# A change to a kernel

A Trainium2 kernel in Tile. Each change is traced through the code before it is run; then its result is given, and at the end why.

## The inputs

From the reference program:

~~~python
D_MODEL = 2048
BATCH = 1
SEQ = 256
DEPTH = 1
N_BRANCH = 4
BR_WIDTH = 512
LRU_BLOCKS = 8
LRU_BLOCK = BR_WIDTH // LRU_BLOCKS
LRU_CONV = 4
LRU_C = 8.0
ATT_GROUPS = ((128, 1), (512, 4), (2048, 16))
ATT_HEADS_PER_GROUP = 4
ATT_HEAD_DIM = BR_WIDTH // ATT_HEADS_PER_GROUP
ATT_HEADS = len(ATT_GROUPS) * ATT_HEADS_PER_GROUP
ATT_QKV = ATT_HEADS * ATT_HEAD_DIM
ATT_SPAN = 128
N_BUCKETS = 32
MAX_DISTANCE = 2048
NEG_INF = -1e30
RWKV_HEAD = 64
RWKV_HEADS = BR_WIDTH // RWKV_HEAD
DECAY_RANK = 64
ICLR_RANK = 64
RWKV_GN_EPS = 64e-5
RWKV_SHIFT_W = 3 * BR_WIDTH + DECAY_RANK + ICLR_RANK
CONF_KERNEL = 31
LN_EPS = 1e-5
ALPHA = (2.0 * DEPTH) ** 0.25
BETA = (8.0 * DEPTH) ** -0.25
IN_SPLITS = (
    BR_WIDTH, BR_WIDTH,
    ATT_QKV, ATT_QKV, ATT_QKV, BR_WIDTH,
    BR_WIDTH, BR_WIDTH, BR_WIDTH, DECAY_RANK, ICLR_RANK, BR_WIDTH,
    BR_WIDTH, BR_WIDTH, BR_WIDTH,
    N_BRANCH * D_MODEL,
)
D_IN = sum(IN_SPLITS)
_first_inputs = setup_inputs
~~~

The reference program's inputs, by name, type and shape:

~~~text
x: float32 [1, 256, 2048]
att_rel_bias: float32 [32, 12]
w_in: float32 [1, 2048, 18048]
b_in: float32 [1, 18048]
lru_conv_w: float32 [1, 4, 512]
lru_conv_b: float32 [1, 512]
lru_gate_a_w: float32 [1, 8, 64, 64]
lru_gate_a_b: float32 [1, 512]
lru_gate_x_w: float32 [1, 8, 64, 64]
lru_gate_x_b: float32 [1, 512]
lru_lambda: float32 [1, 512]
rwkv_mu: float32 [1, 1664]
rwkv_w0: float32 [1, 512]
rwkv_w_up: float32 [1, 64, 512]
rwkv_a0: float32 [1, 512]
rwkv_a_up: float32 [1, 64, 512]
rwkv_k_k: float32 [1, 512]
rwkv_k_a: float32 [1, 512]
rwkv_r_k: float32 [1, 8, 64]
rwkv_gn_g: float32 [1, 512]
rwkv_gn_b: float32 [1, 512]
conf_dw_w: float32 [1, 31, 512]
conf_dw_b: float32 [1, 512]
conf_ln_g: float32 [1, 512]
conf_ln_b: float32 [1, 512]
w_br: float32 [1, 4, 512, 2048]
w_out: float32 [1, 2048, 2048]
ln_g: float32 [1, 2048]
ln_b: float32 [1, 2048]
~~~

## The kernel

This version passes the check below.

~~~python
import math
from collections import deque
from contextlib import ExitStack
import numpy as np
import concourse.bass as bass
import concourse.tile as tile
from concourse import mybir
from concourse._compat import with_exitstack
F32 = mybir.dt.float32
F32R = mybir.dt.float32r
AF = mybir.ActivationFunctionType
ALU = mybir.AluOpType
AX = mybir.AxisListType
PSUM = bass.MemoryType.PSUM
DRAM = bass.MemoryType.DRAM
P = 128
T = 256
DM = 2048
KT = DM // P
KP = 2
BW = 512
NJ = BW // P
CH = 64
NCH = T // CH
ALPHA = 2.0 ** 0.25
DECAY = math.exp(-0.5)
NEG = -1e30
LRU_C = 8.0
AHEAD = 400
C_AX, C_AG, C_Q, C_K, C_V, C_BG = 0, 512, 1024, 2560, 4096, 5632
C_R, C_CK, C_CV, C_WA, C_CG = 6144, 6656, 7168, 7680, 7808
C_DV, C_DL, C_DG, C_M = 8320, 8832, 9344, 9856
PK_CONV, PK_CONVB, PK_GAB, PK_GXB, PK_LAM, PK_W0, PK_A0, PK_KK, PK_KA, PK_RK = 0, 4, 5, 6, 7, 8, 9, 10, 11, 12
PK_GNG, PK_GNB, PK_DWB, PK_CG, PK_CB, PK_DW = 13, 14, 15, 16, 17, 18
N_PK = 49
CS_ID, CS_MASK, CS_SCAN, CS_HS, CS_BLK, CS_ONE, CS_X0 = 0, 128, 256, 512, 544, 672, 800
N_CS = 1312
DISTANCES = ((127, 1, 129), (3, 4, 64), (15, 16, 16))
N_HOT = 209
ONE_PASS = ((0, 512),), ((0, 512), (512, 256), (768, 256))
TWO_PASS = ((1536, 512), (1024, 512), (512, 512)), ((1536, 512), (1024, 512))
class Paced:
    def __init__(self, tc, engine):
        self.tc, self.engine, self.side = tc, engine, False
    def __getattr__(self, name):
        f = getattr(self.engine, name)
        def call(*a, **k):
            ins = f(*a, **k)
            if self.side:
                self.tc.keep_in_program_order(ins)
            return ins
        return call
@with_exitstack
def tile_hybrid(
    ctx, tc, x, x_t, w_in, b_col, b_row, pk, mu, gate_a, gate_x, w_up, rel, w_br, w_out, ln_g, ln_b,
    cst, bsel, hot, out,
):
    nc = tc.nc
    S, G, PE = nc.scalar, nc.gpsimd, nc.tensor
    V = Paced(tc, nc.vector)
    cp = ctx.enter_context(tc.tile_pool(name="cp", bufs=1))
    ap = ctx.enter_context(tc.tile_pool(name="ap", bufs=1))
    rp = ctx.enter_context(tc.tile_pool(name="rp", bufs=1))
    wp = ctx.enter_context(tc.tile_pool(name="wp", bufs=1))
    xp = ctx.enter_context(tc.tile_pool(name="xp", bufs=1))
    bp = ctx.enter_context(tc.tile_pool(name="bp", bufs=1))
    pss = ctx.enter_context(tc.tile_pool(name="pss", bufs=4, space=PSUM))
    psb = ctx.enter_context(tc.tile_pool(name="psb", bufs=4, space=PSUM))
    dp = ctx.enter_context(tc.tile_pool(name="dp", bufs=1, space=DRAM))
    def big(tag, bufs, name, dt=F32):
        pool = ap if tag in ("mx4", "tt") else xp if tag in ("yh", "yl") else bp
        return pool.tile([P, NJ, T], dt, tag=tag, name=name, bufs=bufs)
    def tt(name, dt=F32):
        return big("tt", 5, name, dt)
    def rk(name, dt=F32):
        return big("rk", 12, name, dt)
    def ra(name, shape, dt=F32):
        return bp.tile(shape, dt, tag="ra", name=name, bufs=6)
    def bank(name):
        return psb.tile([P, 512], F32, tag="pb", name=name)
    zero = ra("zero", [P, 512], mybir.dt.bfloat16)
    V.memset(zero, 0.0)
    idle = psb.tile([P, 512], F32, tag="pb", name="idle")
    for _ in range(9):
        PE.matmul(idle, zero[:, 0:P], zero, start=True, stop=True)
    x2 = xp.tile([P, KT, 2, T], F32R, tag="x2", name="x2")
    xh, xl = x2[:, :, 0, :], x2[:, :, 1, :]
    xr = x_t.rearrange("(k p) t -> p k t", p=P)
    def load(t, src):
        tc.keep_in_program_order(nc.sync.dma_start(t, src))
    def load_x(k, n):
        xs = rk("xs")[:, 0:n, :]
        load(xs, xr[:, k : k + n, :])
        return xs
    def split_x(xs, k, n):
        V.tensor_copy(xh[:, k : k + n, :], xs)
        V.tensor_tensor(xl[:, k : k + n, :], xs, xh[:, k : k + n, :].bitcast(F32), op=ALU.subtract)
    bc = cp.tile([P, 141], F32, name="bc")
    cs = cp.tile([P, CS_BLK], F32, name="cs")
    sums = cp.tile([P, CS_X0 - CS_BLK], F32R, name="sums")
    pkt = cp.tile([P, NJ, N_PK], F32, name="pkt")
    mut = cp.tile([P, 13], F32, name="mut")
    upt = cp.tile([P, BW], F32, name="upt")
    bd = []
    def load_parameters():
        for _ in range(4):
            yield pause()
        load(bc, b_col)
        load(mut, mu)
        yield pause()
        load(pkt, pk)
        yield pause()
        load(upt, w_up)
        yield pause()
        load(cs, cst[:, 0:CS_BLK])
        t = rk("sums_f").rearrange("p a b -> p (a b)")[:, 0 : CS_X0 - CS_BLK]
        load(t, cst[:, CS_BLK:CS_X0])
        V.tensor_copy(sums, t)
        yield pause()
        blocks = rk("blocks")
        V.memset(blocks, 0.0)
        bd.extend((blocks[:, :, 0:P], blocks[:, :, P:T]))
        for t, src in zip(bd, (gate_a, gate_x)):
            s4 = src.rearrange("(j e) i o -> i j e o", e=2)
            load(t[0:64, :, 0:64], s4[:, :, 0, :])
            load(t[64:128, :, 64:128], s4[:, :, 1, :])
            yield pause()
    ident = cs[:, CS_ID : CS_ID + P]
    mask = cs[:, CS_MASK : CS_MASK + P]
    blk = sums[:, 0:P]
    ones = sums[:, P : 2 * P]
    scanm = cs[:, CS_SCAN : CS_SCAN + T]
    hsel = cs[:, CS_HS : CS_HS + 32]
    eps_ln = cp.tile([P, 1], F32, name="eps_ln")
    V.memset(eps_ln, 1e-5)
    eps_gn = cp.tile([P, 1], F32, name="eps_gn")
    V.memset(eps_gn, 64e-5)
    def col(i, j):
        return pkt[:, j, i : i + 1]
    def bcol(c):
        return bc[:, c // P : c // P + 1]
    side = deque()
    credit = [0.0]
    def pump(budget):
        V.side = True
        credit[0] = min(credit[0], 0.0) + budget
        while side and credit[0] > 0:
            try:
                cost = next(side[0])
                credit[0] -= cost
            except StopIteration:
                side.popleft()
        V.side = False
    def pause():
        credit[0] = 0.0
        return 1.0
    def drain():
        pump(1e12)
    def fetch(src, c0, n, k, nk, queue=None):
        if nk == 1:
            raw = rk("raw1").rearrange("p a b -> p (a b)")[:, 0:n].rearrange("p (k n) -> p k n", k=1)
        else:
            raw = rp.tile([P, nk, n], F32, tag="raw", name="raw", bufs=4)
        ins = (queue or nc.sync).dma_start(raw, src[:, k : k + nk, c0 : c0 + n])
        if queue:
            tc.keep_in_program_order(ins)
        return raw
    def split(src, c0, n, k, nk, raw=None):
        raw = raw or fetch(src, c0, n, k, nk)
        h = wp.tile([P, nk, n], F32R, tag="wh", name="wh", bufs=3)
        l = wp.tile([P, nk, n], F32R, tag="wl", name="wl", bufs=3)
        with tc.high_priority(offset=AHEAD):
            S.copy(h, raw)
            V.tensor_tensor(l, raw, h.bitcast(F32), op=ALU.subtract)
        return h, l
    def pieces(nk, n):
        kn = KP * 512 // n
        return [(k, kn) for k in range(0, nk, kn)]
    w_in_r = w_in.rearrange("(k p) c -> p k c", p=P)
    w_br_r = w_br.rearrange("(k p) c -> p k c", p=P)
    w_out_r = w_out.rearrange("(k p) c -> p k c", p=P)
    def columns(n):
        ps = [pss.tile([P, 2, T], F32, tag="ps", name="ps") for _ in range((n // P + 1) // 2)]
        return [ps[j // 2][:, j % 2, :] for j in range(n // P)]
    def multiply(ps, h, l, k0, kn, nk, rh, rl, j0=0):
        for j in range(j0, len(ps)):
            for k in range(kn):
                kk = k0 + k
                for i, (w, r) in enumerate(((h, rh), (h, rl), (l, rh))):
                    PE.matmul(
                        ps[j],
                        w[:, k, (j - j0) * P : (j - j0 + 1) * P],
                        r[:, kk, :],
                        start=(kk == 0 and i == 0 and j % 2 == 0),
                        stop=(kk == nk - 1 and i == 2),
                        skip_group_check=True,
                    )
    def channel_major(src, nk, c0, n, rh, rl, budget):
        ps = columns(n)
        for k0, kn in pieces(nk, n):
            multiply(ps, *split(src, c0, n, k0, kn), k0, kn, nk, rh, rl)
            pump(budget * n * kn / (512 * KP))
        return ps
    def wide(c0, stream):
        ps = [pss.tile([P, 512], F32, tag="ps", name="ps") if stream else bank("psq") for _ in range(NJ)]
        for k0, kn in pieces(KT, 512):
            raw = fetch(w_in_r, c0, 512, k0, kn)
            h = [ra("wa", [P, 512], F32R) for _ in range(kn)]
            l = wp.tile([P, kn, 512], F32R, tag="wl", name="wl", bufs=3)
            with tc.high_priority(offset=AHEAD):
                for k in range(kn):
                    S.copy(h[k], raw[:, k, :])
                    V.tensor_tensor(l[:, k, :], raw[:, k, :], h[k].bitcast(F32), op=ALU.subtract)
            for j in range(NJ):
                for k in range(kn):
                    both = x2[:, k0 + k, :, :].rearrange("p a t -> p (a t)")
                    PE.matmul(ps[j], h[k][:, j * P : (j + 1) * P], both, start=(k0 + k == 0), stop=False, skip_group_check=True)
            for j in range(NJ):
                for k in range(kn):
                    PE.matmul(
                        ps[j][:, T:], l[:, k, j * P : (j + 1) * P], xh[:, k0 + k, :], start=False,
                        stop=(k0 + k == KT - 1), skip_group_check=True,
                    )
            pump(BUD)
        return ps
    def opening(cols, budget):
        pss_ = [columns(512) for _ in cols]
        todo = []
        for k0, kn in ((0, 1), (1, 1)) + tuple((k, KP) for k in range(2, KT, KP)):
            todo += [(k0, kn, n, q, T if k0 == 0 and n == 0 else 512) for n in range(2) for q in range(2 if k0 == 0 and n == 0 else 1)]
        def get(k0, kn, n, q, w):
            xs = load_x(k0, kn) if n == 0 and q == 0 else None
            return xs, fetch(w_in_r, cols[n] + q * w, w, k0, kn, S if kn == 1 and n == 0 else nc.sync)
        got = [get(*p) for p in todo[:5]]
        for i, (k0, kn, n, q, w) in enumerate(todo):
            if i >= len(got):
                got.append(get(*todo[i]))
            xs, raw = got[i]
            h, l = split(w_in_r, 0, w, k0, kn, raw)
            if xs is not None:
                split_x(xs, k0, kn)
            multiply(pss_[n][0 : 2 * q + w // P], h, l, k0, kn, KT, xh, xl, 2 * q)
            if n:
                pump(budget * kn)
        return pss_
    def by_token(h, l):
        return [lambda k, t, a=a: a[:, k, t * P : (t + 1) * P] for a in (h, l)]
    def row(src):
        return src.rearrange("(o n) -> o n", o=1).partition_broadcast(P)
    def token_major(src, nk, c0, lh, ll, budget, n=512):
        ps = [pss.tile([P, 512], F32, tag="ps", name="ps") for _ in range(2)]
        for k0, kn in pieces(nk, n):
            h, l = split(src, c0, n, k0, kn)
            for t in range(2):
                for k in range(kn):
                    kk = k0 + k
                    for i, (a, w) in enumerate(((lh, h), (ll, h), (lh, l))):
                        PE.matmul(
                            ps[t][:, 0:n],
                            a(kk, t),
                            w[:, k, :],
                            start=(kk == 0 and i == 0),
                            stop=(kk == nk - 1 and i == 2),
                        )
            pump(budget * n * kn / (512 * KP))
        return ps
    BUD = 1300.0
    def proj(c0, n=512):
        return channel_major(w_in_r, KT, c0, n, xh, xl, BUD)
    def silu_gate(c0, name):
        ps = proj(c0)
        g = tt(name)
        for j in range(NJ):
            b = bcol(c0 + j * P)
            S.activation(g[:, j, :], ps[j], AF.Sigmoid, bias=b)
            V.scalar_tensor_tensor(g[:, j, :], ps[j], b, g[:, j, :], op0=ALU.add, op1=ALU.mult)
        return g
    def gated(y, g, name):
        h = big("yh", 1, name + "h", F32R)
        l = big("yl", 1, name + "l", F32R)
        V.tensor_tensor(g, y, g, op=ALU.mult)
        S.copy(h, g)
        V.tensor_tensor(l, g, h.bitcast(F32), op=ALU.subtract)
        return h, l
    def softplus_neg(res):
        lam = pkt[:, :, PK_LAM]
        t = [cp.tile([P, NJ], F32, name=f"sp{i}") for i in range(6)]
        na, u, s, s2, q, sp = t
        res.append(sp)
        yield 0
        V.tensor_scalar(na, lam, -1.0, None, op0=ALU.mult)
        V.tensor_tensor(na, na, lam, op=ALU.min)
        S.activation(u, na, AF.Exp)
        V.tensor_scalar(s, u, 2.0, None, op0=ALU.add)
        V.reciprocal(s, s)
        V.tensor_tensor(s, s, u, op=ALU.mult)
        V.tensor_tensor(s2, s, s, op=ALU.mult)
        V.memset(q, 1.0 / 17)
        for n in (15, 13, 11, 9, 7, 5, 3, 1):
            V.tensor_tensor(q, q, s2, op=ALU.mult)
            V.tensor_scalar(q, q, 1.0 / n, None, op0=ALU.add)
        V.tensor_tensor(q, q, s, op=ALU.mult)
        V.tensor_scalar(sp, lam, -1.0, 0.0, op0=ALU.mult, op1=ALU.max)
        V.scalar_tensor_tensor(sp, q, 2.0, sp, op0=ALU.mult, op1=ALU.add)
        V.tensor_scalar(sp, sp, LRU_C, None, op0=ALU.mult)
        yield 2500
    def pad_tile(name):
        return ap.tile([P, NJ, 288], F32, tag="pad", name=name, bufs=1)
    def lru(ax, sps, res):
        (sp8,) = sps
        u = tt("u")
        for j in range(NJ):
            V.tensor_scalar(u[:, j, :], ax[:, j, :], col(PK_CONV + 3, j), col(PK_CONVB, j), op0=ALU.mult, op1=ALU.add)
            for back in range(1, 4):
                o = u[:, j, back:T]
                V.scalar_tensor_tensor(o, ax[:, j, 0 : T - back], col(PK_CONV + 3 - back, j), o, op0=ALU.mult, op1=ALU.add)
            yield 1300
        th = tt("th")
        gi = tt("gi")
        for j in range(NJ):
            ps = bank("psg")
            PE.matmul(ps[:, 0:T], bd[0][:, j, :], u[:, j, :], start=True, stop=True)
            PE.matmul(ps[:, T:], bd[1][:, j, :], u[:, j, :], start=False, stop=True, skip_group_check=True)
            S.activation(th[:, j, :], ps[:, 0:T], AF.Sigmoid, bias=col(PK_GAB, j))
            S.activation(gi[:, j, :], ps[:, T:], AF.Sigmoid, bias=col(PK_GXB, j))
            yield 0
        rd = tt("rd")
        rs = tt("rs")
        for j in range(NJ):
            V.tensor_scalar(th[:, j, :], th[:, j, :], sp8[:, j : j + 1], None, op0=ALU.mult)
        yield 800
        S.activation(rd, th, AF.Exp, scale=-1.0)
        S.activation(th, th, AF.Tanh, scale=0.5)
        V.tensor_scalar(rd, rd, 0.5, 0.5, op0=ALU.mult, op1=ALU.add)
        V.scalar_tensor_tensor(rs, th, 1.0, rd, op0=ALU.add, op1=ALU.mult)
        yield 1700
        V.scalar_tensor_tensor(rd, rs, 2.0, rd, op0=ALU.subtract, op1=ALU.mult)
        yield 1100
        V.tensor_scalar(rs, th, 1e-33, None, op0=ALU.max)
        S.activation(rs, rs, AF.Sqrt)
        V.tensor_tensor(u, gi, u, op=ALU.mult)
        yield 1700
        V.scalar_tensor_tensor(th, th, 1e17, rs, op0=ALU.mult, op1=ALU.min)
        yield 1100
        V.scalar_tensor_tensor(th, th, -2.0, rd, op0=ALU.mult, op1=ALU.mult)
        yield 1100
        V.tensor_tensor(u, u, th, op=ALU.mult)
        yield 1100
        V.tensor_scalar(rd, rd, -2.0, -1.0, op0=ALU.mult, op1=ALU.add)
        yield 600
        y = gi
        for j in range(NJ):
            V.tensor_tensor_scan(y[:, j, :], rd[:, j, :], u[:, j, :], 0.0, ALU.mult, ALU.add)
        yield 1400
        res.append(y)
    def parts(src, alloc):
        h, l = alloc("sh", F32R), alloc("sl", F32R)
        S.copy(h, src)
        V.tensor_tensor(l, src, h.bitcast(F32), op=ALU.subtract)
        return h, l
    def total(ps, hl):
        for j in range(NJ):
            for i, r in enumerate(hl):
                PE.matmul(ps[:, 0:T], ones, r[:, j, :], start=(j == 0 and i == 0), stop=(j == NJ - 1 and i == 1))
    def conformer(cu, res):
        acc = tt("acc")
        for w in range(31):
            for j in range(NJ):
                if w == 0:
                    V.tensor_scalar(acc[:, j, :], cu[:, j, 0:T], col(PK_DW, j), col(PK_DWB, j), op0=ALU.mult, op1=ALU.add)
                else:
                    V.scalar_tensor_tensor(
                        acc[:, j, :], cu[:, j, w : w + T], col(PK_DW + w, j), acc[:, j, :], op0=ALU.mult, op1=ALU.add
                    )
                yield 400
        ps = bank("psm")
        total(ps, parts(acc, tt))
        mean = bp.tile([P, T], F32, tag="s1", name="mean", bufs=4)
        S.activation(mean, ps[:, 0:T], AF.Copy, scale=1.0 / BW)
        V.tensor_tensor(acc, acc, mean[:, None, :].to_broadcast([P, NJ, T]), op=ALU.subtract)
        sq = tt("csq")
        S.activation(sq, acc, AF.Square)
        yield 1100
        ps = bank("psv")
        total(ps, parts(sq, tt))
        rstd = bp.tile([P, T], F32, tag="s1", name="rstd", bufs=4)
        S.activation(rstd, ps[:, 0:T], AF.Sqrt, bias=eps_ln, scale=1.0 / BW)
        V.reciprocal(rstd, rstd)
        V.tensor_tensor(acc, acc, rstd[:, None, :].to_broadcast([P, NJ, T]), op=ALU.mult)
        yield 1500
        for j in range(NJ):
            S.activation(sq[:, j, :], acc[:, j, :], AF.Sigmoid, bias=col(PK_CB, j), scale=col(PK_CG, j))
            V.tensor_scalar(acc[:, j, :], acc[:, j, :], col(PK_CG, j), col(PK_CB, j), op0=ALU.mult, op1=ALU.add)
        V.tensor_tensor(acc, acc, sq, op=ALU.mult)
        yield 1900
        res.append(acc)
    def group_sum(hl, name):
        ps = [bank(name) for _ in range(2)]
        for j in range(NJ):
            for i, r in enumerate(hl):
                PE.matmul(
                    ps[j // 2][:, (j % 2) * T : (j % 2) * T + T],
                    blk,
                    r[:, j, :],
                    start=(j % 2 == 0 and i == 0),
                    stop=(i == 1),
                    skip_group_check=True,
                )
        return [p.rearrange("p (j t) -> p j t", j=2) for p in ps]
    def head_rsqrt(src, name, floor=None, eps=None, scale=1.0):
        sel = rk("sel").rearrange("p a b -> p (a b)")
        G.dma_start(sel[0:8, 0:512], bsel)
        selr = rk("selr", F32R).rearrange("p a b -> p (a b)")
        V.tensor_copy(selr[0:8, 0:512], sel[0:8, 0:512])
        ps = bank(name)
        for j in range(NJ):
            PE.matmul(ps[0:8, 0:T], hsel[:, j * 8 : j * 8 + 8], src[:, j, :], start=(j == 0), stop=(j == NJ - 1))
        r8 = sel[0:8, 512 : 512 + T]
        if floor is None:
            S.activation(r8, ps[0:8, 0:T], AF.Sqrt, bias=eps[0:8], scale=scale)
        else:
            V.tensor_scalar(r8, ps[0:8, 0:T], floor, None, op0=ALU.max)
            S.activation(r8, r8, AF.Sqrt)
        V.reciprocal(r8, r8)
        yield 2400
        h8, l8 = selr[0:8, 512 : 512 + T], selr[0:8, 512 + T : 512 + 2 * T]
        V.tensor_copy(h8, r8)
        V.tensor_tensor(l8, r8, h8.bitcast(F32), op=ALU.subtract)
        yield 600
        out = [bank(name) for _ in range(2)]
        for j in range(NJ):
            for i, r in enumerate((h8, l8)):
                PE.matmul(
                    out[j // 2][:, (j % 2) * T : (j % 2) * T + T],
                    selr[0:8, j * P : (j + 1) * P],
                    r,
                    start=(j % 2 == 0 and i == 0),
                    stop=(i == 1),
                    skip_group_check=True,
                )
        yield [p.rearrange("p (j t) -> p j t", j=2) for p in out]
    def half(a, h):
        return a[64 * h : 64 * h + 64]
    def rwkv(craw, cwa, res):
        rkv = []
        for n in range(3):
            c = craw[n]
            d = rk("d")
            V.tensor_tensor(d[:, :, 1:T], c[:, :, 0 : T - 1], c[:, :, 1:T], op=ALU.subtract)
            V.tensor_scalar(d[:, :, 0:1], c[:, :, 0:1], -1.0, None, op0=ALU.mult)
            yield 1200
            for j in range(NJ):
                m = mut[:, n * NJ + j : n * NJ + j + 1]
                V.scalar_tensor_tensor(d[:, j, :], d[:, j, :], m, c[:, j, :], op0=ALU.mult, op1=ALU.add)
            yield 1300
            rkv.append(d)
        r, kx, vv = rkv
        wa = bp.tile([P, T], F32, tag="s1", name="wa", bufs=4)
        V.tensor_tensor(wa[:, 1:T], cwa[:, 0 : T - 1], cwa[:, 1:T], op=ALU.subtract)
        V.tensor_scalar(wa[:, 0:1], cwa[:, 0:1], -1.0, None, op0=ALU.mult)
        V.scalar_tensor_tensor(wa, wa, mut[:, 12:13], cwa, op0=ALU.mult, op1=ALU.add)
        S.activation(wa[0:64], wa[0:64], AF.Tanh)
        yield 700
        sg = rk("sg")
        a = rk("a")
        for j in range(NJ):
            ps = bank("pswa")
            PE.matmul(ps[:, 0:T], upt[0:64, j * P : (j + 1) * P], wa[0:64], start=True, stop=True)
            S.activation(sg[:, j, :], ps[:, 0:T], AF.Sigmoid, bias=col(PK_W0, j))
            ps = bank("pswa")
            PE.matmul(ps[:, 0:T], upt[64:128, j * P : (j + 1) * P], wa[64:128], start=True, stop=True)
            S.activation(a[:, j, :], ps[:, 0:T], AF.Sigmoid, bias=col(PK_A0, j))
            yield 0
        kk = rk("kk")
        for j in range(NJ):
            V.tensor_scalar(kk[:, j, :], kx[:, j, :], col(PK_KK, j), None, op0=ALU.mult)
        sq = rk("sq")
        S.activation(sq, kk, AF.Square)
        yield 900
        for ps in head_rsqrt(sq, "psn", floor=1e-24):
            if not isinstance(ps, list):
                yield ps
        for i in range(2):
            V.tensor_tensor(kk[:, 2 * i : 2 * i + 2, :], kk[:, 2 * i : 2 * i + 2, :], ps[i], op=ALU.mult)
            yield 600
        kc = rk("kc")
        for j in range(NJ):
            V.tensor_scalar(kc[:, j, :], a[:, j, :], -1.0, col(PK_KA, j), op0=ALU.add, op1=ALU.mult)
        V.scalar_tensor_tensor(kc, kc, 1.0, kx, op0=ALU.add, op1=ALU.mult)
        yield 2000
        bn = rk("bn")
        for j in range(NJ):
            V.scalar_tensor_tensor(bn[:, j, :], r[:, j, :], col(PK_RK, j), kc[:, j, :], op0=ALU.mult, op1=ALU.mult)
        yield 1300
        ps = group_sum(parts(bn, rk), "psbn")
        for i in range(2):
            V.tensor_tensor(bn[:, 2 * i : 2 * i + 2, :], ps[i], vv[:, 2 * i : 2 * i + 2, :], op=ALU.mult)
        yield 1200
        lc = rk("lc")
        for j in range(NJ):
            V.tensor_tensor_scan(lc[:, j, :], scanm, sg[:, j, :], 0.0, ALU.mult, ALU.add)
        yield 1400
        V.tensor_tensor(sg, lc, sg, op=ALU.subtract)
        S.activation(sg, sg, AF.Exp, scale=-DECAY)
        yield 1100
        pt = rk("pt")
        S.activation(pt, lc, AF.Exp, scale=-DECAY)
        S.activation(lc, lc, AF.Exp, scale=DECAY)
        V.tensor_tensor(a, kk, a, op=ALU.mult)
        yield 1100
        V.scalar_tensor_tensor(kk, kk, -1.0, sg, op0=ALU.mult, op1=ALU.mult)
        yield 1100
        V.tensor_tensor(r, r, pt, op=ALU.mult)
        yield 1100
        wt = []
        for c in range(NCH):
            w = rk("wt").rearrange("p a b -> p (a b)").rearrange("p (j e n) -> p j e n", j=NJ, e=2)
            ts = slice(c * CH, (c + 1) * CH)
            for h in range(2):
                S.copy(half(w, h)[:, :, h, 0:64], half(kk, h)[:, :, ts])
                S.copy(half(w, h)[:, :, h, 64:128], half(r, h)[:, :, ts])
            yield 0
            wt.append(w)
        bh, kh = a, kc
        V.tensor_tensor(bh, bh, lc, op=ALU.mult)
        yield 1100
        V.tensor_tensor(kh, kh, lc, op=ALU.mult)
        pc = bp.tile([P, NJ, NCH], F32, tag="pc", name="pc", bufs=1)
        V.tensor_copy(pc, pt.rearrange("p j (c t) -> p j c t", c=NCH)[:, :, :, CH - 1])
        yield 1200
        pcb = pc[:, :, :, None].to_broadcast([P, NJ, NCH, CH])
        scr1 = dp.tile([NCH, NJ, 2, CH, CH], F32, name="scr1")
        ab = []
        for c in range(NCH):
            ts = slice(c * CH, (c + 1) * CH)
            pab = bank("pab").rearrange("p (j n) -> p j n", j=NJ)
            pak = bank("pak").rearrange("p (j n) -> p j n", j=NJ)
            for j in range(NJ):
                for h in range(2):
                    rhs = half(wt[c], h)[:, j, h, :]
                    PE.matmul(half(pab, h)[:, j, :], half(bh, h)[:, j, ts], rhs, start=True, stop=True)
                    PE.matmul(half(pak, 1 - h)[:, j, :], half(kh, h)[:, j, ts], rhs, start=True, stop=True)
            t = ra("ab", [P, NJ, P])
            V.tensor_tensor(t, pab, mask[:, None, :].to_broadcast([P, NJ, P]), op=ALU.mult)
            for h in range(2):
                V.tensor_tensor(
                    half(wt[c], 1 - h)[:, :, h, :],
                    half(pak, 1 - h),
                    half(mask, 1 - h)[:, None, :].to_broadcast([64, NJ, P]),
                    op=ALU.mult,
                )
            for h in range(2):
                G.dma_start(scr1[c, :, h].rearrange("j s t -> s j t"), half(t, h)[:, :, 0:64])
            yield 1900
            ab.append(t)
        al = rk("al").rearrange("p a b -> p (a b)").rearrange("p (s t) -> p s t", s=32)
        s1 = scr1.rearrange("c j e s t -> (c j e) s t")
        for b in range(2):
            for u in range(2):
                q = 2 * b + u
                G.dma_start(al[32 * q : 32 * q + 32], s1[:, 32 * b : 32 * b + 32, 32 * b : 32 * b + 32])
        V.memset(al.rearrange("p s t -> p (s t)")[:, 0 : 32 * 32 : 33], 1.0)
        xw = rk("xw").rearrange("p a b -> p (a b)")
        xs_ = xw[:, 0:512].rearrange("p (c i) -> p c i", c=16)
        G.dma_start(xw[:, 0:512], cst[:, CS_X0 : CS_X0 + 512])
        tm = xw[:, 512:1024].rearrange("p (c i) -> p c i", c=16)
        yield 100
        for i in range(1, 32):
            V.tensor_tensor(
                tm[:, :, 0 : i + 1],
                al[:, 0 : i + 1, i][:, None, :].to_broadcast([P, 16, i + 1]),
                xs_[:, :, 0 : i + 1],
                op=ALU.mult,
            )
            V.tensor_reduce(xs_[:, :, i], tm[:, :, 0 : i + 1], axis=AX.X, op=ALU.add)
            yield 400 + 34 * i
        xu = rk("xu").rearrange("p a b -> p (a b)")
        V.tensor_copy(xu[0:64, 0:512].rearrange("p (i c) -> p i c", i=32), xs_[0:64].rearrange("p c i -> p i c"))
        scr2 = dp.tile([2, 2, NCH * NJ, 2, 16, 32], F32, name="scr2")
        scr3 = dp.tile([2, NCH * NJ, 2, 32, 16], F32, name="scr3")
        G.dma_start(scr2.rearrange("b u q e c i -> (b u q e) (c i)"), xw[:, 0:512])
        G.dma_start(scr3.rearrange("u q e i c -> (u q e) (i c)"), xu[0:64, 0:512])
        xt = rk("xt").rearrange("p a b -> p (a b)").rearrange("p (q t) -> p q t", q=16)
        x11 = rk("x11").rearrange("p a b -> p (a b)")[:, 0:512].rearrange("p (q t) -> p q t", q=16)
        for h in range(2):
            V.memset(xt[64 * h + 32 : 64 * h + 64, :, 0:32], 0.0)
            for u in range(2):
                for b in range(2):
                    p0 = 64 * h + 32 * b + 16 * u
                    G.dma_start(xt[p0 : p0 + 16, :, 32 * b : 32 * b + 32], scr2[b, u, :, h].rearrange("q c i -> c q i"))
                G.dma_start(x11[64 * h : 64 * h + 32, :, 16 * u : 16 * u + 16], scr3[u, :, h].rearrange("q i c -> i q c"))
        yield 500
        pp = bank("pp").rearrange("p (q t) -> p q t", q=16)
        p1 = xu[:, 512:1024].rearrange("p (q t) -> p q t", q=16)
        for c in range(NCH):
            for j in range(NJ):
                for h in range(2):
                    lo, hi = slice(64 * h, 64 * h + 32), slice(64 * h + 32, 64 * h + 64)
                    PE.matmul(
                        pp[hi, c * NJ + j, :], ab[c][lo, j, 32:64], x11[lo, c * NJ + j, :], start=True, stop=True,
                        tile_position=(64 * h, 64 * h + 32),
                    )
        for h in range(2):
            hi = slice(64 * h + 32, 64 * h + 64)
            S.copy(p1[hi], pp[hi])
        yield 0
        pp = bank("pp2").rearrange("p (q t) -> p q t", q=16)
        for q in range(NCH * NJ):
            for h in range(2):
                lo, hi = slice(64 * h, 64 * h + 32), slice(64 * h + 32, 64 * h + 64)
                PE.matmul(
                    pp[lo, q, :], p1[hi, q, :], xt[hi, q, 32:64], start=True, stop=True,
                    tile_position=(64 * h + 32, 64 * h),
                )
        for h in range(2):
            lo = slice(64 * h, 64 * h + 32)
            S.copy(xt[lo, :, 32:64], pp[lo])
        yield 0
        sv = [rk("sv").rearrange("p a b -> p (a b)").rearrange("p (c j e n) -> p c j e n", c=2, j=NJ, e=2) for _ in range(2)]
        for m in range(2):
            pv = bank("pv").rearrange("p (j n) -> p j n", j=NJ)
            for j in range(NJ):
                PE.transpose(pv[:, j, :], vv[:, j, m * P : (m + 1) * P], ident)
            ph = pv.rearrange("p j (e n) -> p (j e) n", e=2)
            m8 = bp.tile([P, 2 * NJ], F32, tag="m8", name="m8", bufs=2)
            V.tensor_reduce(m8, ph, axis=AX.X, op=ALU.add)
            V.tensor_scalar(m8, m8, -1.0 / 64, None, op0=ALU.mult)
            vc = ra("vc", [P, NJ, P])
            V.tensor_tensor(
                vc.rearrange("p j (e n) -> p (j e) n", e=2), ph, m8[:, :, None].to_broadcast([P, 2 * NJ, CH]), op=ALU.add
            )
            yield 1300
            for c in range(2):
                src = half(vc, c)
                S.copy(sv[m][64:128, c, :, 0, :], src[:, :, 0:64])
                S.copy(sv[m][0:64, c, :, 1, :], src[:, :, 64:128])
            yield 0
        for h in range(2):
            V.memset(half(sv[0], h)[:, 0, :, h, :], 0.0)
        wy = rk("wy")
        for c in range(NCH):
            s = sv[c // 2][:, c % 2]
            bks = ra("bks", [P, NJ, 2, CH])
            for i, t in enumerate((bh, kh)):
                V.tensor_tensor(bks[:, :, i, :], t[:, :, c * CH : (c + 1) * CH], pcb[:, :, c, :], op=ALU.mult)
            pt_ = bank("pbk").rearrange("p (j n) -> p j n", j=NJ)
            for j in range(NJ):
                PE.transpose(pt_[:, j, :], bks[:, j, :, :].rearrange("p a b -> p (a b)"), ident)
            bk = ra("bk", [P, NJ, 2, CH])
            S.copy(bk[:, :, 0, :], pt_[:, :, 0:64])
            S.copy(bk[64:128, :, 1, :], pt_[0:64, :, 64:128])
            S.copy(bk[0:64, :, 1, :], pt_[64:128, :, 64:128])
            yield 0
            pu = bank("pu").rearrange("p (j n) -> p j n", j=2 * NJ)
            for j in range(NJ):
                for h in range(2):
                    PE.matmul(half(pu, h)[:, j, :], wt[c][:, j, h, 0:64], s[:, j, h, :], start=True, stop=True)
            us = bp.tile([P, NJ, CH], F32, tag="s1", name="us", bufs=4)
            V.tensor_copy(us, pu[:, 0:NJ, :])
            py = bank("py").rearrange("p (j n) -> p j n", j=2 * NJ)
            for j in range(NJ):
                for h in range(2):
                    PE.matmul(
                        half(py, h)[:, j, :], s[:, j, h, :], wt[c][:, j, h, 64:128], start=(j == 0), stop=False,
                        skip_group_check=True,
                    )
            if c < NCH - 1:
                sd = bp.tile([P, NJ, CH], F32, tag="s1", name="sd", bufs=4)
                for h in range(2):
                    V.tensor_tensor(
                        half(sd, h), half(s, h)[:, :, h, :],
                        half(pc, h)[:, :, c : c + 1].to_broadcast([64, NJ, CH]), op=ALU.mult,
                    )
            yield 1000
            psa = bank("psa").rearrange("p (j n) -> p j n", j=2 * NJ)
            for j in range(NJ):
                for h in range(2):
                    PE.matmul(
                        half(psa, h)[:, j, :], half(xt, h)[:, c * NJ + j, :], half(us, h)[:, j, :], start=True, stop=True
                    )
            for h in range(2):
                V.tensor_copy(half(s, h)[:, :, h, :], half(psa, h)[:, 0:NJ, :])
            yield 700
            if c < NCH - 1:
                pst = bank("pst").rearrange("p (j n) -> p j n", j=2 * NJ)
                for j in range(NJ):
                    for h in range(2):
                        PE.matmul(half(pst, h)[:, j, :], bk[:, j, h, :], s[:, j, h, :], start=True, stop=True)
                sn = sv[(c + 1) // 2][:, (c + 1) % 2]
                for h in range(2):
                    V.tensor_tensor(half(sn, h)[:, :, h, :], half(pst, h)[:, 0:NJ, :], half(sd, h), op=ALU.add)
            for j in range(NJ):
                for h in range(2):
                    PE.matmul(
                        half(py, h)[:, j, :], half(s, h)[:, j, h, :], half(ab[c], h)[:, j, 64:128], start=False, stop=True,
                        skip_group_check=True,
                    )
            S.copy(wy[:, :, c * CH : (c + 1) * CH], py[:, 0:NJ, :])
            yield 700
        sq = rk("sq2")
        S.activation(sq, wy, AF.Square)
        yield 1200
        for ps in head_rsqrt(sq, "psvar", eps=eps_gn, scale=1.0 / 64):
            if not isinstance(ps, list):
                yield ps
        for i in range(2):
            V.tensor_tensor(wy[:, 2 * i : 2 * i + 2, :], wy[:, 2 * i : 2 * i + 2, :], ps[i], op=ALU.mult)
            yield 600
        for j in range(NJ):
            V.tensor_scalar(wy[:, j, :], wy[:, j, :], col(PK_GNG, j), col(PK_GNB, j), op0=ALU.mult, op1=ALU.add)
        yc = tt("yc")
        V.tensor_tensor(yc, wy, bn, op=ALU.add)
        yield 1900
        res.append(yc)
    frow = [dp.tile([4, 384], F32, name=f"frow{g}") for g in range(3)]
    fscr = [dp.tile([P, 4, 384], F32, name=f"fscr{g}") for g in range(3)]
    def bias_rows():
        rl = cp.tile([32, 12], F32, name="rl")
        load(rl, rel)
        ht = ra("ht", [32, N_HOT])
        load(ht, hot)
        for _ in range(4):
            yield pause()
        k = 0
        for g, (first, step, n) in enumerate(DISTANCES):
            hm = ra("hm", [4, 384])
            V.memset(hm, NEG)
            ps = bank("psf")
            tc.keep_in_program_order(
                PE.matmul(ps[0:4, 0:n], rl[:, 4 * g : 4 * g + 4], ht[:, k : k + n], start=True, stop=True)
            )
            V.tensor_copy(hm[:, first : first + (n - 1) * step + 1 : step], ps[0:4, 0:n])
            G.dma_start(frow[g], hm)
            G.dma_start(fscr[g], frow[g][None, :, :].to_broadcast([P, 4, 384]))
            k += n
            yield 600
    def bias_tiles():
        hb = []
        for g in range(3):
            f0 = fscr[g][:, :, :]
            t = rk("hb")
            G.dma_start(t, bass.AP(f0.tensor, f0.offset + P - 1, [[4 * 384 - 1, P], [384, 4], [1, T]]))
            hb.append(t)
        return hb
    def attention(qt, kt, vt, hb, res):
        scale = P ** -0.5
        y = tt("yb")
        for h in range(4):
            p0 = ra("p0", [P, 3, T])
            p1 = ra("p1", [P, 3, P])
            for q in range(2):
                w = P * (q + 1)
                lg = ra("lg", [P, 3, T])
                for g in range(3):
                    ps = bank("psl")
                    PE.matmul(ps[:, 0:w], qt[g][:, h, q * P : (q + 1) * P], kt[g][:, h, 0:w], start=True, stop=True)
                    V.scalar_tensor_tensor(
                        lg[:, g, 0:w], ps[:, 0:w], scale, hb[g][:, h, T - w : T], op0=ALU.mult, op1=ALU.add
                    )
                yield 1000
                mx = bp.tile([P, 1], F32, tag="mx", name="mx", bufs=4)
                V.tensor_reduce(mx, lg[:, :, 0:w], axis=AX.XY, op=ALU.max, negate=True)
                dn = bp.tile([P, 1], F32, tag="dn", name="dn", bufs=4)
                S.activation(lg[:, :, 0:w], lg[:, :, 0:w], AF.Exp, bias=mx, accum_out=dn)
                V.reciprocal(dn, dn)
                V.tensor_scalar(lg[:, :, 0:w], lg[:, :, 0:w], dn, None, op0=ALU.mult)
                yield 1300
                ps = bank("pst0")
                for g in range(3):
                    PE.transpose(ps[:, g * P : (g + 1) * P], lg[:, g, 0:P], ident)
                S.copy(p0[:, :, q * P : (q + 1) * P], ps[:, 0 : 3 * P].rearrange("p (g k) -> p g k", g=3))
                if q:
                    ps = bank("pst1")
                    for g in range(3):
                        PE.transpose(ps[:, g * P : (g + 1) * P], lg[:, g, P:T], ident)
                    V.tensor_copy(p1, ps[:, 0 : 3 * P].rearrange("p (g k) -> p g k", g=3))
                yield 200
            po = bank("po")
            for g in range(3):
                PE.matmul(po[:, 0:T], vt[g][:, 0, h * P : (h + 1) * P], p0[:, g, :], start=(g == 0), stop=False, skip_group_check=True)
            for g in range(3):
                PE.matmul(po[:, P:T], vt[g][:, 1, h * P : (h + 1) * P], p1[:, g, :], start=False, stop=(g == 2), skip_group_check=True)
            S.copy(y[:, h, :], po[:, 0:T])
            yield 0
        res.append(y)
    mixed = [big("mx4", 4, f"mixed{c}").rearrange("p a b -> p (a b)").rearrange("p (t n) -> p t n", t=2) for c in range(4)]
    mhl = []
    def merge(n, yh, yl, first, last):
        for c in range(4):
            c0 = C_M + n * DM + c * 512
            bias = bp.tile([P, 512], F32, tag="bm", name="bm", bufs=2)
            load(bias, row(b_row[c0 : c0 + 512]))
            ps = token_major(w_in_r, KT, c0, *by_token(xh, xl), BUD)
            gs = []
            for t in range(2):
                g = bp.tile([P, 512], F32, tag="mg", name="mg", bufs=2)
                V.tensor_tensor(g, ps[t], bias, op=ALU.add)
                S.activation(g, g, AF.Sigmoid)
                gs.append(g)
            if last and c == 3:
                m2 = xp.tile([P, KT, 2, T], F32R, tag="x2", name="m2")
                mhl.extend(m2[:, :, i, :] for i in range(2))
                side.extend(channels(i) for i in range(3))
            pb = token_major(w_br_r[:, n * NJ : (n + 1) * NJ, :], NJ, c * 512, *by_token(yh, yl), BUD)
            for t in range(2):
                m = mixed[c][:, t, :]
                if first:
                    V.tensor_tensor(m, pb[t], gs[t], op=ALU.mult)
                else:
                    V.tensor_tensor(gs[t], pb[t], gs[t], op=ALU.mult)
                    V.tensor_tensor(m, m, gs[t], op=ALU.add)
        if last:
            side.append(channels(3))
    def channels(c):
        mh, ml = mhl
        for b in range(2):
            js = slice(4 * c + 2 * b, 4 * c + 2 * b + 2)
            ps = bank("pm").rearrange("p (j t) -> p j t", j=2)
            for j in range(2):
                for t in range(2):
                    PE.transpose(
                        ps[:, j, t * P : (t + 1) * P], mixed[c][:, t, (2 * b + j) * P : (2 * b + j + 1) * P], ident
                    )
            S.copy(mh[:, js, :], ps)
            V.tensor_tensor(ml[:, js, :], ps, mh[:, js, :].bitcast(F32), op=ALU.subtract)
            yield 400
    sps = []
    side.append(load_parameters())
    side.append(softplus_neg(sps))
    side.append(bias_rows())
    def biased(t, c0, ps):
        for j in range(NJ):
            S.activation(t[:, j, :], ps[j], AF.Identity, bias=bcol(c0 + j * P))
        return t
    def shifted(c0, name):
        return biased(rk(name), c0, proj(c0))
    ya, yb, yc, yd = [], [], [], []
    cu = pad_tile("cu")
    V.memset(cu[:, :, 0:30], 0.0)
    ps, pd = opening((C_AX, C_DL), BUD)
    ax = biased(rk("ax"), C_AX, ps)
    for j in range(NJ):
        S.activation(cu[:, j, 30 : 30 + T], pd[j], AF.Sigmoid, bias=bcol(C_DL + j * P))
    side.append(lru(ax, sps, ya))
    ps = proj(C_DV)
    for j in range(NJ):
        o = cu[:, j, 30 : 30 + T]
        V.scalar_tensor_tensor(o, ps[j], bcol(C_DV + j * P), o, op0=ALU.add, op1=ALU.mult)
    side.append(conformer(cu, yd))
    craw = [shifted(C_R, "cr")]
    cwa = bp.tile([P, T], F32, tag="s1", name="cwa", bufs=4)
    ps = proj(C_WA, 128)
    S.activation(cwa, ps[0], AF.Identity, bias=bcol(C_WA))
    craw += [shifted(C_CK, "ck"), shifted(C_CV, "cv")]
    side.append(rwkv(craw, cwa, yc))
    def finish(gen_res):
        while not gen_res:
            pump(1)
    ga = silu_gate(C_AG, "ga")
    finish(ya)
    yha = gated(ya[0], ga, "ya")
    merge(0, *yha, True, False)
    gd = silu_gate(C_DG, "gd")
    finish(yd)
    yhd = gated(yd[0], gd, "yd")
    merge(3, *yhd, False, False)
    finish(yc)
    gc = silu_gate(C_CG, "gc")
    yhc = gated(yc[0], gc, "yc")
    qk = []
    for i in range(6):
        c0 = C_Q + i * 512
        t = rk("qt" if i < 3 else "kt")
        pairs = 0 < i < 5
        ps = wide(c0, i % 2) if pairs else proj(c0)
        for j in range(NJ):
            S.activation(t[:, j, :], ps[j][:, T:] if pairs else ps[j], AF.Identity, bias=bcol(c0 + j * P))
            if pairs:
                V.tensor_tensor(t[:, j, :], t[:, j, :], ps[j][:, 0:T], op=ALU.add)
        qk.append(t)
    qt, kt = qk[0:3], qk[3:6]
    vt = []
    for g in range(3):
        bv = ra("bv", [P, 512])
        G.dma_start(bv, row(b_row[C_V + g * 512 : C_V + (g + 1) * 512]))
        ps = token_major(w_in_r, KT, C_V + g * 512, *by_token(xh, xl), BUD)
        t = rk("vt").rearrange("p a b -> p (a b)").rearrange("p (t n) -> p t n", t=2)
        for i in range(2):
            V.tensor_tensor(t[:, i, :], ps[i], bv, op=ALU.add)
        vt.append(t)
    hb = bias_tiles()
    side.append(attention(qt, kt, vt, hb, yb))
    gb = silu_gate(C_BG, "gb")
    merge(2, *yhc, False, False)
    finish(yb)
    yhb = gated(yb[0], gb, "yb")
    drain()
    merge(1, *yhb, False, True)
    z = [[tt("z").rearrange("p a b -> p (a b)") for _ in range(2)] for _ in range(2)]
    for t in range(2):
        for i in range(2):
            G.dma_start(z[t][i], x[t * P : (t + 1) * P, i * 1024 : (i + 1) * 1024])
    lng = [big("mx4", 4, "lng").rearrange("p a b -> p (a b)") for _ in range(2)]
    lnb = [big("mx4", 4, "lnb").rearrange("p a b -> p (a b)") for _ in range(2)]
    for i in range(2):
        G.dma_start(lng[i], row(ln_g[i * 1024 : (i + 1) * 1024]))
        G.dma_start(lnb[i], row(ln_b[i * 1024 : (i + 1) * 1024]))
    rows = []
    for i in range(2):
        r = rk("rows").rearrange("p a b -> p (a b)")[0:2, :]
        for q, src in enumerate((ln_g, ln_b)):
            G.dma_start(r[q : q + 1, :], src[i * 1024 : (i + 1) * 1024].rearrange("(o n) -> o n", o=1))
        rows.append(r)
    nb2 = [cp.tile([P, 2], F32, name=f"nb{t}") for t in range(2)]
    for t in range(2):
        V.memset(nb2[t], 1.0)
    st = [cp.tile([P, 5, 6], F32, name=f"st{t}") for t in range(2)]
    def mix(i):
        return lambda k, t: mhl[i][:, k, t * P : (t + 1) * P]
    def residual(t, c, c0, n, ps):
        zc = z[t][c0 // 1024][:, c0 % 1024 : c0 % 1024 + n]
        V.scalar_tensor_tensor(zc, zc, ALPHA, ps[:, 0:n], op0=ALU.mult, op1=ALU.add)
        V.bn_stats(st[t][:, c, :], zc)
    def cut(tiles, c0, n):
        return tiles[c0 // 1024][:, c0 % 1024 : c0 % 1024 + n]
    def store(t, c0, n, i):
        (nc.sync if i % 2 else S).dma_start(out[t * P : (t + 1) * P, c0 : c0 + n], cut(z[t], c0, n))
    def scaled(t):
        for c0, n in ONE_PASS[t]:
            V.tensor_tensor(cut(z[t], c0, n), cut(z[t], c0, n), cut(lng, c0, n), op=ALU.mult)
    rstds = []
    def norm(t):
        mv = cp.tile([P, 2], F32, name=f"mv{t}")
        V.bn_aggr(mv, st[t])
        nm = cp.tile([P, 1], F32, name=f"nm{t}")
        V.tensor_scalar(nm, mv[:, 0:1], -1.0, None, op0=ALU.mult)
        rstd = cp.tile([P, 1], F32, name=f"rstd{t}")
        rstds.append(rstd)
        S.activation(rstd, mv[:, 1:2], AF.Sqrt, bias=eps_ln)
        for i, (c0, n) in enumerate(TWO_PASS[t]):
            zc = cut(z[t], c0, n)
            V.scalar_tensor_tensor(zc, zc, nm, cut(lng, c0, n), op0=ALU.add, op1=ALU.mult)
            if i == 0:
                V.reciprocal(rstd, rstd)
                V.tensor_tensor(nb2[t][:, 0:1], nm, rstd, op=ALU.mult)
            V.scalar_tensor_tensor(zc, zc, rstd, cut(lnb, c0, n), op0=ALU.mult, op1=ALU.add)
            store(t, c0, n, i)
            if t and not i:
                ended(0, shift(0))
    def shift(t):
        ps = bank("pn")
        PE.transpose(ps[0:2, 0:P], nb2[t], ident)
        lt = bp.tile([P, T], F32, tag="s1", name="lt", bufs=4)[0:2, 0:P]
        S.copy(lt, ps[0:2, 0:P])
        r = []
        for c0, n in ONE_PASS[t]:
            ps = bank("pn")
            PE.matmul(ps[:, 0:n], lt, cut(rows, c0, n), start=True, stop=True)
            r.append(ps)
        return r
    def ended(t, ps):
        for i, (c0, n) in enumerate(ONE_PASS[t]):
            zc = cut(z[t], c0, n)
            V.scalar_tensor_tensor(zc, zc, rstds[t], ps[i][:, 0:n], op0=ALU.mult, op1=ALU.add)
            store(t, c0, n, i + t)
    lasth = [rk("lasth", F32R) for _ in range(4)]
    lastl = [rk("lastl", F32R) for _ in range(4)]
    for i, (c0, n) in enumerate(((0, 512), (512, 512), (1024, 512), (1536, 256))):
        ps = token_major(w_out_r, KT, c0, mix(0), mix(1), BUD, n)
        for t in range(2):
            residual(t, i, c0, n, ps[t])
    for k in range(0, KT, 4):
        raw = rp.tile([P, 4, T], F32, tag="raw", name="raw", bufs=4)
        nc.sync.dma_start(raw, w_out_r[:, k : k + 4, DM - T :])
        S.copy(lasth[k // 4], raw)
        V.tensor_tensor(lastl[k // 4], raw, lasth[k // 4].bitcast(F32), op=ALU.subtract)
    V.side = True
    for t in range(2):
        scaled(t)
    for t in range(2):
        ps = pss.tile([P, 512], F32, tag="ps", name="ps")
        for k in range(KT):
            for i, (a, w) in enumerate(((0, lasth), (1, lasth), (0, lastl))):
                PE.matmul(ps[:, 0:T], mix(a)(k, t), w[k // 4][:, k % 4, :], start=(k == 0 and i == 0), stop=(k == KT - 1 and i == 2))
        residual(t, 4, DM - T, T, ps)
        norm(t)
    ended(1, shift(1))
    V.side = False
def _constants():
    cs = np.zeros((P, N_CS), np.float32)
    p = np.arange(P)
    cs[p, CS_ID + p] = 1.0
    s = p % 64
    t = np.arange(64)
    cs[:, CS_MASK : CS_MASK + 64] = s[:, None] < t[None, :]
    cs[:, CS_MASK + 64 : CS_MASK + 128] = s[:, None] <= t[None, :]
    cs[:, CS_BLK : CS_BLK + P] = (p[:, None] // 64) == (p[None, :] // 64)
    cs[:, CS_ONE : CS_ONE + P] = 1.0
    cs[:, CS_SCAN : CS_SCAN + T] = np.arange(T) % CH != 0
    head = 2 * np.arange(NJ)[None, :] + (p // 64)[:, None]
    hsel = (head[:, :, None] == np.arange(8)).astype(np.float32)
    cs[:, CS_HS : CS_HS + 32] = hsel.reshape(P, 32)
    bsel = np.ascontiguousarray(hsel.transpose(2, 1, 0)).reshape(8, BW)
    u = (p // 32) % 2
    cs[:, CS_X0 :] = (16 * u[:, None, None] + np.arange(16)[None, :, None] == np.arange(32)[None, None, :]).reshape(P, 512)
    hot = np.zeros((32, N_HOT), np.float32)
    k = 0
    for first, step, n in DISTANCES:
        for i in range(n):
            d = 255 - (first + step * i)
            if d < 16:
                b = d
            else:
                b = min(31, 16 + int(np.int32(np.log(np.float64(d) / 16) / math.log(2048 / 16) * 16)))
            hot[b, k] = 1.0
            k += 1
    return cs, bsel, hot
_OUT = (1, 256, 2048)
def _arrays(i):
    f = {k: np.asarray(v)[0] if k != "att_rel_bias" else np.asarray(v) for k, v in i.items()}
    rows = [f["lru_conv_w"]]
    for k in (
        "lru_conv_b", "lru_gate_a_b", "lru_gate_x_b", "lru_lambda", "rwkv_w0", "rwkv_a0", "rwkv_k_k", "rwkv_k_a",
        "rwkv_r_k", "rwkv_gn_g", "rwkv_gn_b", "conf_dw_b", "conf_ln_g", "conf_ln_b",
    ):
        rows.append(f[k].reshape(1, BW))
    rows.append(f["conf_dw_w"])
    pk = np.concatenate(rows, 0).reshape(N_PK, NJ, P).transpose(2, 1, 0)
    cs, bsel, hot = _constants()
    a = {
        "x": f["x"],
        "x_t": f["x"].T,
        "w_in": f["w_in"],
        "b_col": f["b_in"].reshape(-1, P).T,
        "b_row": f["b_in"],
        "pk": pk,
        "mu": f["rwkv_mu"].reshape(-1, P).T,
        "gate_a": f["lru_gate_a_w"],
        "gate_x": f["lru_gate_x_w"],
        "w_up": np.concatenate([f["rwkv_w_up"], f["rwkv_a_up"]], 0),
        "rel": f["att_rel_bias"],
        "w_br": f["w_br"].reshape(-1, DM),
        "w_out": f["w_out"],
        "ln_g": f["ln_g"],
        "ln_b": f["ln_b"],
        "cst": cs,
        "bsel": bsel,
        "hot": hot,
    }
    return {k: np.ascontiguousarray(v) for k, v in a.items()}
def kernel(**inputs):
    import concourse.bacc as bacc
    from concourse.bass_utils import run_bass_kernel_spmd
    nc = bacc.Bacc("TRN2", target_bir_lowering=False, num_devices=1)
    arrays, args = {}, []
    for name, a in _arrays(inputs).items():
        arrays[f"in_{name}"] = a
        args.append(nc.dram_tensor(f"in_{name}", a.shape, mybir.dt.from_np(a.dtype), kind="ExternalInput").ap())
    out = nc.dram_tensor("out_0", (T, DM), F32, kind="ExternalOutput").ap()
    with tile.TileContext(nc, schedule_with_timeline_sim=True) as tc:
        tile_hybrid(tc, *args, out)
    r = run_bass_kernel_spmd(nc, [arrays], core_ids=[0])
    return r.results[0]["out_0"].reshape(_OUT)
~~~

## The check

Each version is built for the chip and then run in the instruction-level simulator with its race detector on. The run must end, and the outputs must be finite and agree with the reference within bounds. A version can fail by a data race, a semaphore race, a deadlock, NaN or inf, wrong values, a read of memory that it has not written, or a refusal by the build. The simulator fills memory that was never written with NaN and refuses most reads of bytes that still belong to an earlier tile. Tile gives a tile its slot at its first write; tiles of one tag take their slots in the order in which the code first writes them, while other ready work may be reordered; a deadlock over slots is found when the kernel is built.

## Change 1, to the kernel above

~~~diff
--- before.py
+++ after.py
@@ -783,6 +783,7 @@
             S.copy(y[:, h, :], po[:, 0:T])
             yield 0
         res.append(y)
+    identr = cp.tile([P, P], F32R, name="identr")
     mixed = [big("mx4", 4, f"mixed{c}").rearrange("p a b -> p (a b)").rearrange("p (t n) -> p t n", t=2) for c in range(4)]
     mhl = []
     def merge(n, yh, yl, first, last):
@@ -798,6 +799,7 @@
                 S.activation(g, g, AF.Sigmoid)
                 gs.append(g)
             if last and c == 3:
+                V.tensor_copy(identr, ident)
                 m2 = xp.tile([P, KT, 2, T], F32R, tag="x2", name="m2")
                 mhl.extend(m2[:, :, i, :] for i in range(2))
                 side.extend(channels(i) for i in range(3))
@@ -815,14 +817,23 @@
         mh, ml = mhl
         for b in range(2):
             js = slice(4 * c + 2 * b, 4 * c + 2 * b + 2)
-            ps = bank("pm").rearrange("p (j t) -> p j t", j=2)
-            for j in range(2):
-                for t in range(2):
-                    PE.transpose(
-                        ps[:, j, t * P : (t + 1) * P], mixed[c][:, t, (2 * b + j) * P : (2 * b + j + 1) * P], ident
-                    )
-            S.copy(mh[:, js, :], ps)
-            V.tensor_tensor(ml[:, js, :], ps, mh[:, js, :].bitcast(F32), op=ALU.subtract)
+            src = mixed[c][:, :, 2 * b * P : (2 * b + 2) * P]
+            h = ra("th", [P, 2, 2 * P], F32R)
+            l = ra("tl", [P, 2, 2 * P], F32R)
+            S.copy(h, src)
+            V.tensor_tensor(l, src, h.bitcast(F32), op=ALU.subtract)
+            for a, m in ((h, mh), (l, ml)):
+                ps = bank("pm").rearrange("p (j t) -> p j t", j=2)
+                for j in range(2):
+                    for t in range(2):
+                        PE.matmul(
+                            ps[:, j, t * P : (t + 1) * P], a[:, t, j * P : (j + 1) * P], identr,
+                            start=(j == 0 and t == 0), stop=True, skip_group_check=True,
+                        )
+                if a is h:
+                    S.copy(m[:, js, :], ps)
+                else:
+                    V.tensor_copy(m[:, js, :], ps)
             yield 400
     sps = []
     side.append(load_parameters())
~~~

### Trace

1. The diff by hunk.
 - Hunk 1: adds `identr`, a `cp` tile [128,128] F32R, 512 bytes per partition, bufs=1.
 - Hunk 2: `V.tensor_copy(identr, ident)` inside `if last and c == 3`, before `m2` and before the side generators are queued.
 - Hunk 3: `channels(c)` drops the fp32 `PE.transpose` into one `pm` bank. It now splits `mixed[c]` into `h`, `l` (tag `ra`, [128,2,256] F32R, 2048 bytes), multiplies each by `identr` into its own `pm` bank (tag `pb`), and copies the banks to `mh` and `ml`.

2. Who writes `identr` before it is read? The only reader is `channels`. Its generators enter `side` at `side.extend(channels(i) for i in range(3))` and, for c=3, after the loop. Both come after the copy, and `last` is True only in `merge(1, ...)`, so the copy is traced once. Generator bodies run only at `pump`, so the read is always traced after the write, and Tile draws the read-after-write dependency. All 128×128 elements are written from `cs`, loaded from `cst` during `load_parameters`. The name is bound before `merge` and `channels` are called.

3. Space, in bytes per partition, small tiles rounded to 32.
 - `cp`: bc 576, cs 2176, sums 1024, pkt 800, mut 64, upt 2048, two eps 64, six sp 192, rl 64, nb 64, st 256, mv/nm/rstd 192: 7520.
 - `ap`: mx4 16384, tt 20480, pad 4608: 41472.
 - `rp`: 16384. `wp`: 24576. `xp`: 32768 + 8192 = 40960.
 - `bp`: rk 49152, ra 6×3072 = 18432, s1 4096, bm 4096, mg 4096, pc 64, m8 64, mx and dn 256: 80256.
 - The sum is 211168 before and 211680 after. The Trainium skill's SBUF page gives 224 KiB less 16 KiB of descriptor scratch, about 208 KiB. That leaves about 1,200 bytes. The new `ra` tiles need 2048, below the 3072 that `p0` and `lg` already set, so tag `ra` does not grow.

4. Does the product give the transpose in the right place? `src = mixed[c][:, :, 2*b*P : (2*b+2)*P]` has shape [128, 2, 256]: token in the partition, t, channel. For c=0, b=0, j=1, t=1: lhsT = `a[:, 1, 128:256]`, rhs = `identr`. The output at (m, n) is the sum over k of a[k,1,128+m]·I[k,n], which is a[n,1,128+m]. It lands at `ps[:, 1, 128:256]`, channel tile j=1, tokens 128..255. For c=3, b=1: js = 14:16, source channels 256..511 of chunk 3, tile 14 + j. This is the old mapping `(2 * b + j) * P`.

5. Are the values equal? Formerly mh = round(x) and ml = round(x − mh), after the transpose. Now the same rounding precedes it. Each output sums one value times 1.0 and 127 products with 0. `h` and `l` are already rounded to F32R, so the identity product and the second copy into F32R keep them. The operands are finite, so 0·value makes no NaN. Closed as equal.

6. Written bits inside one bank. First trip: j=0, t=0 has start=True, which on trn2 clears bits over the whole 2 KiB bank and the four quadrants written (M=128), then sets columns 0:128. The next three have start=False at columns 128:256, 256:384 and 384:512: bits clear, so they overwrite. Could a later one be issued ahead of the clear? All four write one bank of one tile on TensorE; Tile's same-bank tracking leaves them in queue order, and the skill's PSUM page says matmuls start and complete in program order. Even an earlier start=False write would be stale only if ordering were lost, and the tracker prevents that. `skip_group_check=True` covers the shared bank.

7. Operand legality. Both matmul operands are F32R tiles written by S.copy or V.tensor_tensor or V.tensor_copy with F32R output, the form `split` uses. Moving width is 128, output is 512 bytes of fp32 inside one bank, K=128, M=128. `S.copy(m[:, js, :], ps)` and `V.tensor_copy(m[:, js, :], ps)` read PSUM and write SBUF with shapes [128,2,256] on both sides. The V subtraction has two SBUF inputs, both starting at partition 0, so no quadrant mismatch.

8. Is all of `m2` written before it is read? Costs are unchanged at 400 per yield. In c=3 of `merge(1)`, two pumps of 1300 run after `side.extend`. First: 1300, 900, 500, 100, −300: four yields, channels(0) and (1). Second: 1000, 600, 200, then the StopIteration pops: channels(2) complete. Then `channels(3)` is appended; the first piece of the first `token_major(w_out_r...)` reads k=0,1 (channels 0), and its pump runs both halves of channels(3). Tiles 12..15 are read at k0=12 and k0=14, later. `V.tensor_copy(ml)` no longer depends on `mh`; it touches disjoint bytes of `m2`, and either may go first once the old x2 readers, all traced before, have finished.

9. Slots and cycles. `ra` has 6 slots; after `finish(yb)` and `drain()` all earlier `ra` users have all their accessors traced and need nothing from `channels`. Eight trips make 16 new tiles, order h,l,h,l; each frees after its four matmuls, `h` also after the V subtraction that reads it. With the third trip three pairs occupy 6 slots and the fourth waits for pair one, whose matmuls need only `identr` and a bank.
 `pb` has 4 slots; each trip uses two, freed by the S or V copy. V in side mode keeps order: l(b0), ml(b0), l(b1). ml(b0) waits on matmuls of l(b0), already ahead of it; l(b1) waits on S.copy of h(b1), which waits only on a slot and on `mixed`. h(b1) needs nothing behind ml(b0) on V. No cycle appears.

10. `lng`/`lnb` take the four `mx4` slots and are traced before channels(3). Their DMAs wait for `mixed` to be released. The readers of `mixed[3]` are now S.copy and the V subtraction of step 7, neither of which needs GpSimd or `lng`; `scaled` and `norm`, the V readers of `lng`, are traced after channels(3). That wait is met.

11. Weighing. No fault was found. The riskiest new access is the start=False group in the `pm` bank, closed by `start=(j == 0 and t == 0)` with disjoint columns; next is the 512-byte `identr`, closed by a margin of about 1,200 bytes. The forecast is that the version ends with matching values.

Verdict before the run: it passes the check (chance of passing: 90 in 100).

### Result

The version passed the check.

## Why change 1 passed

A near version read memory that it had not written, or went out of bounds:

~~~text
RuntimeError: Attempt to read data for sbuf tensor cs_95 (id: 9) accessed memory that's uninitialized
~~~

From that version to this one:

~~~diff
--- before.py
+++ after.py
@@ -785,5 +785,4 @@
         res.append(y)
     identr = cp.tile([P, P], F32R, name="identr")
-    V.tensor_copy(identr, ident)
     mixed = [big("mx4", 4, f"mixed{c}").rearrange("p a b -> p (a b)").rearrange("p (t n) -> p t n", t=2) for c in range(4)]
     mhl = []
@@ -801,4 +800,5 @@
                 gs.append(g)
             if last and c == 3:
+                V.tensor_copy(identr, ident)
                 m2 = xp.tile([P, KT, 2, T], F32R, tag="x2", name="m2")
                 mhl.extend(m2[:, :, i, :] for i in range(2))
~~~

The riskiest point is where `identr` gets its data. `ident` is a view of `cs`, and `cs` is written only by `load(cs, cst[:, 0:CS_BLK])` inside the generator `load_parameters`. That body is traced only by `pump`, after `side.append(load_parameters())`, and `cs` comes after several `pause()` yields.

The near version put `V.tensor_copy(identr, ident)` beside the tile's declaration, ahead of that append. No write of `cs` had been traced yet, so Tile had no producer to make the copy wait for. The message names `cs_95` as uninitialized, which matches that copy, the line that moved.

Here the copy stands under `if last and c == 3`. Only `merge(1, *yhb, False, True)` reaches it, long after `finish(ya)`, and `lru` stands behind `load_parameters` in `side`, so the load of `cs` precedes the copy. The copy in turn precedes `side.extend(channels(i) for i in range(3))`, hence every read of `identr`. The rule comes from the code and the message: a read must be traced after its write.

The bank is sound too. One `start=(j == 0 and t == 0)` is followed by disjoint columns whose bits are clear, the overwrite case on the Trainium skill's PSUM page. The identity product keeps values already rounded to F32R.

On a chip. No chip run of this version is shown, and a pass in the simulator leaves that open.

The trace in hindsight. The forecast was right. Step 2 places the copy before the generators that read `identr`, which alone does not decide it. It says `cs` is "loaded from `cst` during `load_parameters`" but never shows that this generator has run by then; `finish(ya)` does, since `lru` stands behind `load_parameters` in `side`, and that is the side the near version broke. Step 11 also ranks the bank group above this access.

Recounted: 211168 bytes before, 211680 after, about 1,200 left; pumps of four yields, then two; js 14:16 all hold.

The pass settles, for the simulator, the doubts on space, slots and cycles, operand legality and values.

To carry over. When a change adds a setup copy from a tile that a deferred generator fills, check that the generator's load has already been pumped where the copy is traced, as well as that the copy comes before its own readers.
